# Start-up loads, first normalisation and the hand-over from attention to the branch products: finer waits and reordered work on every engine

A Trainium2 kernel in raw Bass, reviewed for correctness before it was run.

## The reference

~~~python
import jax, jax.numpy as jnp
from jax import lax
import numpy as np
D_MODEL = 2048
BATCH = 1
SEQ = 512
DEPTH = 1
CHUNK = 64
HEAD_DIM = 64
EPS = 1e-5
A_Q_HEADS = 16
A_KV_HEADS = 4
A_GROUP = A_Q_HEADS // A_KV_HEADS
A_WINDOW = 128
A_PREV_CHUNKS = A_WINDOW // CHUNK - 1
A_WIDTH = A_Q_HEADS * HEAD_DIM
A_KV_WIDTH = A_KV_HEADS * HEAD_DIM
B_HEADS = 16
B_PREV_CHUNKS = 8
B_REL_CLIP = 256
B_WIDTH = B_HEADS * HEAD_DIM
IN_WIDTH = A_WIDTH + 2 * A_KV_WIDTH + 3 * B_WIDTH
D_FF = 4 * D_MODEL
NEG_INF = -1e30
kernel_name = "gated_chunk_hybrid_swa_relbias_encoder"
def rms_norm(x, g):
    xf = x.astype(jnp.float32)
    y = xf * lax.rsqrt(jnp.mean(xf * xf, axis=-1, keepdims=True) + EPS)
    return (y * g.astype(jnp.float32)).astype(x.dtype)
def gather_band(k, n_prev):
    b, s, h, d = k.shape
    nc = s // CHUNK
    kc = k.reshape(b, nc, CHUNK, h, d)
    kp = jnp.pad(kc, ((0, 0), (n_prev, 0), (0, 0), (0, 0), (0, 0)))
    band = jnp.stack([kp[:, j:j + nc] for j in range(n_prev + 1)], axis=2)
    return band.reshape(b, nc, (n_prev + 1) * CHUNK, h, d)
def band_valid(nc, n_prev):
    c = np.arange(nc)[:, None]
    j = np.arange((n_prev + 1) * CHUNK)[None, :]
    return jnp.asarray(c - n_prev + j // CHUNK >= 0)
def band_rel(n_prev):
    i = np.arange(CHUNK)[:, None]
    j = np.arange((n_prev + 1) * CHUNK)[None, :]
    return n_prev * CHUNK + i - j
def chunk_band_attention(q, k, v, n_prev, bias, sinks):
    b, s, hk, g, dh = q.shape
    nc = s // CHUNK
    kw = (n_prev + 1) * CHUNK
    qc = q.reshape(b, nc, CHUNK, hk, g, dh)
    kb = gather_band(k, n_prev)
    vb = gather_band(v, n_prev)
    sc = jnp.einsum('bnqhgd,bnkhd->bnhgqk', qc, kb).astype(jnp.float32) * (dh ** -0.5) + bias
    valid = band_valid(nc, n_prev)[None, :, None, None, None, :]
    sc = jnp.where(valid, sc, NEG_INF)
    if sinks is not None:
        sink = jnp.broadcast_to(sinks.astype(jnp.float32)[None, None, :, :, None, None],
                                sc.shape[:-1] + (1,))
        p = jax.nn.softmax(jnp.concatenate([sc, sink], axis=-1), axis=-1)[..., :kw]
    else:
        p = jax.nn.softmax(sc, axis=-1)
    o = jnp.einsum('bnhgqk,bnkhd->bnqhgd', p.astype(v.dtype), vb)
    return o.reshape(b, s, hk * g * dh)
def alibi_bias():
    slopes = (2.0 ** (-8.0 * np.arange(1, A_Q_HEADS + 1) / A_Q_HEADS)).astype(np.float32)
    dist = np.abs(band_rel(A_PREV_CHUNKS)).astype(np.float32)
    bias = -slopes.reshape(A_KV_HEADS, A_GROUP)[:, :, None, None] * dist[None, None]
    return jnp.asarray(bias)
def rel_pos_bias(table):
    idx = np.clip(band_rel(B_PREV_CHUNKS), -B_REL_CLIP, B_REL_CLIP) + B_REL_CLIP
    return table.astype(jnp.float32)[:, idx][:, None]
def setup_inputs(seed: int = 0) -> dict:
    key = jax.random.key(seed)
    ks = jax.random.split(key, 16)
    f32 = jnp.float32
    def w(k, shape, fan_in):
        return jax.random.normal(k, shape, f32) * (fan_in ** -0.5)
    return {
        "x": jax.random.normal(ks[0], (BATCH, SEQ, D_MODEL), f32),
        "norm_mix_g": 1.0 + 0.05 * jax.random.normal(ks[1], (DEPTH, D_MODEL), f32),
        "w_in": w(ks[2], (DEPTH, D_MODEL, IN_WIDTH), D_MODEL),
        "a_sinks": 0.5 * jax.random.normal(ks[3], (DEPTH, A_KV_HEADS, A_GROUP), f32),
        "b_rel_bias": 0.1 * jax.random.normal(ks[4], (DEPTH, B_HEADS, 2 * B_REL_CLIP + 1), f32),
        "w_branch_a": w(ks[5], (DEPTH, A_WIDTH, D_MODEL), A_WIDTH),
        "w_branch_b": w(ks[6], (DEPTH, B_WIDTH, D_MODEL), B_WIDTH),
        "w_gate": w(ks[7], (DEPTH, D_MODEL, 2 * D_MODEL), D_MODEL),
        "w_out": w(ks[8], (DEPTH, D_MODEL, D_MODEL), D_MODEL),
        "norm_mlp_g": 1.0 + 0.05 * jax.random.normal(ks[9], (DEPTH, D_MODEL), f32),
        "w_mlp_in": w(ks[10], (DEPTH, D_MODEL, D_FF), D_MODEL),
        "w_mlp_out": w(ks[11], (DEPTH, D_FF, D_MODEL), D_FF),
        "norm_final_g": 1.0 + 0.05 * jax.random.normal(ks[12], (D_MODEL,), f32),
    }
def reference(x, norm_mix_g, w_in, a_sinks, b_rel_bias, w_branch_a, w_branch_b, w_gate,
              w_out, norm_mlp_g, w_mlp_in, w_mlp_out, norm_final_g):
    b, s, _ = x.shape
    bias_a = alibi_bias()
    h = x
    for l in range(DEPTH):
        xn = rms_norm(h, norm_mix_g[l])
        proj = xn @ w_in[l]
        o1 = A_WIDTH
        o2 = o1 + A_KV_WIDTH
        o3 = o2 + A_KV_WIDTH
        o4 = o3 + B_WIDTH
        o5 = o4 + B_WIDTH
        q_a = proj[..., :o1].reshape(b, s, A_KV_HEADS, A_GROUP, HEAD_DIM)
        k_a = proj[..., o1:o2].reshape(b, s, A_KV_HEADS, HEAD_DIM)
        v_a = proj[..., o2:o3].reshape(b, s, A_KV_HEADS, HEAD_DIM)
        q_b = proj[..., o3:o4].reshape(b, s, B_HEADS, 1, HEAD_DIM)
        k_b = proj[..., o4:o5].reshape(b, s, B_HEADS, HEAD_DIM)
        v_b = proj[..., o5:].reshape(b, s, B_HEADS, HEAD_DIM)
        att_a = chunk_band_attention(q_a, k_a, v_a, A_PREV_CHUNKS, bias_a, a_sinks[l])
        att_b = chunk_band_attention(q_b, k_b, v_b, B_PREV_CHUNKS,
                                     rel_pos_bias(b_rel_bias[l]), None)
        y_a = att_a @ w_branch_a[l]
        y_b = att_b @ w_branch_b[l]
        gates = jax.nn.sigmoid(xn @ w_gate[l])
        merged = gates[..., :D_MODEL] * y_a + gates[..., D_MODEL:] * y_b
        h = h + merged @ w_out[l]
        hn = rms_norm(h, norm_mlp_g[l])
        u = jnp.square(jax.nn.relu(hn @ w_mlp_in[l]))
        h = h + u @ w_mlp_out[l]
    return rms_norm(h, norm_final_g)
_drawn_inputs = setup_inputs
def setup_inputs(seed=0):
    import zlib
    import numpy as np
    out = dict(_drawn_inputs(seed))
    spreads = {}
    factors = {'norm_mix_g': 4.055, 'a_sinks': 52.776, 'b_rel_bias': 8.0, 'norm_mlp_g': 2.921}
    for name, (base, spread) in spreads.items():
        noise = np.random.default_rng([zlib.crc32(name.encode()), seed]).standard_normal(out[name].shape)
        drawn = base * np.exp(spread * noise) if base else spread * noise
        out[name] = __import__('jax').numpy.asarray(drawn.astype(out[name].dtype))
    for name, factor in factors.items():
        out[name] = (out[name] * factor).astype(out[name].dtype)
    return out
~~~

## The kernel before

This version passed the check below.

Parts that the change does not touch are left out, as marked.

~~~python
from contextlib import ExitStack
import numpy as np
import concourse.bass as bass
from concourse import mybir
F32 = mybir.dt.float32
F32R = mybir.dt.float32r
ALU = mybir.AluOpType
ACT = mybir.ActivationFunctionType
AX = mybir.AxisListType
P = 128
D = 2048
SEQ = 512
CHUNK = 64
DH = 64
A_HEADS, A_KV, B_HEADS = 16, 4, 16
HEADS = A_HEADS + B_HEADS
A_WIDTH, A_KVW, B_WIDTH = A_HEADS * DH, A_KV * DH, B_HEADS * DH
REL = 256
D_FF = 4 * D
EPS = 1e-5
MASKED = -1e30
LOWEST = -3.0e38
KB = D // P
TT = SEQ // P
CB = 256
KU = 4
QC = 512
LAND, SPLIT = 4, 2
FC = D_FF // D
CB_CHUNK = D // CB
STRIP = 512
REL_ROW = 640
BLOCKS = ([("k", "a", 0), ("v", "a", 0), ("q", "a", 0), ("q", "a", 1), ("k", "b", 0), ("q", "a", 2),
# ... lines 34 to 40 left out
SCORES_AT = [13 + 2 * k for k in range(16)] + [46, 48, 51, 53, 56, 59, 62, 65, 68, 71, 74, 76, 78, 81, 83, 85]
TURN_AT = [n + 1 for n in SCORES_AT]
PV_AT = [n + 2 for n in SCORES_AT]
# ... lines 44 to 65 left out
PV_BANK = 7
PROBS = sum(n for _, n, _, _, _ in head_tiles(HEADS - 1))
def build(nc, x, w_in, a_sinks, b_rel_bias, w_branch_a, w_branch_b, w_gate, w_out,
          w_mlp_in, w_mlp_out, norm_final_g, norm_gains, identity_in, alibi_in, out):
    rel_rows = nc.dram_tensor("rel_rows", (B_HEADS, REL_ROW), F32, kind="Internal").ap()
    x_tiles = x[0].rearrange("(t p) d -> p t d", p=P)
    out_tiles = out[0].rearrange("(t p) d -> p t d", p=P)
    def rows(w):
# ... lines 74 to 76 left out
    with ExitStack() as ctx:
        def sb(name, shape, dt=F32, into=ctx):
            return into.enter_context(nc.sbuf_tensor(name, shape, dt))
        def sem(name):
            return ctx.enter_context(nc.semaphore(name))
        bank = ctx.enter_context(nc.psum_tensor("bank", [P, 8, 512], F32))
# ... lines 83 to 114 left out
        gain_row = sb("gain_row", [P, D])
        x_tok = stream[:].rearrange("p (t d) -> p t d", t=TT)
        feat = stream[:].rearrange("p (k s) -> p k s", k=KB)
        gate = side[:].rearrange("p (s m b n) -> p s m b n", s=2, m=2, b=2)
        x_again = side[:].rearrange("p (s t n) -> p s t n", s=2, t=TT)
        rms_diagonal = side[:, 3072:3584].rearrange("p (t n) -> p t n", t=TT)
        ones = side[:, 3584:3584 + P]
        scaled = side[:, 2048:4096].rearrange("p (b n) -> p b n", b=4)
        rel_table = side[0:B_HEADS, D:D + REL_ROW]
        relu_z = side[:, 0:1024]
        relu_sq = side[:, 1024:2048]
        def v_part(s, part):
            return v_parts[:, s, :, :, part * DH:(part + 1) * DH].rearrange("p t h d -> p (t h) d")
        def block_parts(c):
            kind, mixer, i = BLOCKS[c]
            if kind == "q" and mixer == "a":
                r = slice((i % 2) * DH, (i % 2 + 1) * DH)
                return scaled[r], q_hi[r], q_lo[r]
            if kind == "q":
                s = slice(2 * (i % 2), 2 * (i % 2) + 2)
                return scaled[:, 0:2, :], q_hi[:, s, :], q_lo[:, s, :]
            s = slot_of(mixer, i)
            if kind == "k":
                return scaled[:, 0:2, :], k_hi[:, s], k_lo[:, s]
            return (scaled[:, 0:2, :].rearrange("p b (t h d) -> p (b t h) d", t=2, h=4),
                    v_part(s, 0), v_part(s, 1))
        x_landed = [sem(f"x_landed{g}") for g in range(4)]
        const_landed = sem("const_landed")
        rel_landed = sem("rel_landed")
        rel_extended = sem("rel_extended")
        rel_stored = sem("rel_stored")
        squared = sem("squared")
        others_squared = sem("others_squared")
        stat_step = sem("stat_step")
        var_ready = sem("var_ready")
        ones_ready = sem("ones_ready")
        root_ready = sem("root_ready")
        diagonal_ready = sem("diagonal_ready")
        row_made = sem("row_made")
        row_ready = sem("row_ready")
        turned = sem("turned")
        norm_hi = sem("norm_hi")
        norm_lo = sem("norm_lo")
        scaled_ready = sem("scaled_ready")
        unit_landed = [sem(f"unit_landed{s}") for s in range(LAND)]
        unit_hi = sem("unit_hi")
        unit_lo = sem("unit_lo")
        unit_used = sem("unit_used")
        proj_hi = sem("proj_hi")
        proj_ready = sem("proj_ready")
        gate_ready = sem("gate_ready")
        strip_landed = [sem("strip_landed0"), sem("strip_landed1")]
# ... lines 167 to 175 left out
        pt_lo_done = sem("pt_lo_done")
        pv_done = sem("pv_done")
        att_lo = sem("att_lo")
        att_ready = sem("att_ready")
# ... lines 180 to 200 left out
        B4 = B3 + 8
        N_BLOCKS1 = len(BLOCKS)
        NBR = D // CB
        SQUARED_X = 4 * 2
        FIRST_PAIRS, PAIRS = (4, 6, 0, 2, 0, 2, 4, 6), (0, 2, 4, 6, 0, 2, 4, 6)
        ROUND = 4 * (TT - 1)
        SPREAD_BANK = 6
# ... lines 208 to 213 left out
        def _(sp):
            def load(b, u, src, width):
                s = u % LAND
                if not (isinstance(b, int) and b == 0):
                    sp.wait_ge(unit_lo, 4 * b + (u - LAND + 1))
                dst = landing[:, s, :].rearrange("p (k n) -> p k n", n=width)
                sp.dma_start(dst, src).then_inc(unit_landed[s], 16)
            def load_block(b, w, col, units=4):
                for u in range(units):
                    load(b, u, w[:, KU * u:KU * (u + 1), bass.ds(col, CB)], CB)
            def strip(h):
                if h >= 2:
                    sp.wait_ge(biased, TT * (h - 1))
                if h < A_HEADS:
                    sp.dma_start(strips[:, h % 2, 0:2 * P], alibi_in[h]).then_inc(strip_landed[h % 2], 16)
                else:
                    if h == A_HEADS:
                        sp.wait_ge(rel_stored, 16)
                    row = bass.AP(rel_rows.tensor, (h - A_HEADS) * REL_ROW, [[1, P], [1, STRIP]])
                    sp.dma_start(strips[:, h % 2, :], row).then_inc(strip_landed[h % 2], 16)
            def load_x(g):
                cols = slice(g * QC, (g + 1) * QC)
                sp.dma_start(x_tok[:, :, cols], x_tiles[:, :, cols]).then_inc(x_landed[g], 16)
            load_x(0)
            n = 0
            for c, (kind, mixer, i) in enumerate(BLOCKS):
                if kind == "g":
                    w, col = wga, (0 if mixer == "a" else D) + i * CB
                else:
                    w, col = win, COL0[kind, mixer] + i * CB
                for u in range(KU):
                    load(c, u, w[:, KU * u:KU * (u + 1), col:col + CB], CB)
                    if c == 0 and u < 3:
                        load_x(u + 1)
                    if c == 0 and u == 3:
                        sp.wait_ge(rel_extended, 1)
                        sp.dma_start(rel_rows, rel_table).then_inc(rel_stored, 16)
                        strip(0)
                        strip(1)
                    if n - 6 in SCORES_AT and SCORES_AT.index(n - 6) + 2 < HEADS:
                        strip(SCORES_AT.index(n - 6) + 2)
                    n += 1
            def load_branches(b, nb):
                for u in range(2):
                    load(b, u, wba[:, KU * u:KU * (u + 1), bass.ds(nb * CB, CB)], CB)
                for u in range(2):
                    load(b, 2 + u, wbb[:, KU * u:KU * (u + 1), bass.ds(nb * CB, CB)], CB)
            with sp.Fori(0, LOOP2) as i:
                for j in range(2):
                    b = i * PER2 + (B2 + 3 * j)
# ... lines 264 to 268 left out
            for q in range(4):
                for u in range(8):
                    cols = slice(q * QC, (q + 1) * QC)
                    load(B3 + 2 * q + u // 4, u % 4, wout[:, 2 * u:2 * u + 2, cols], QC)
                    if u == 5:
                        for r in ((0, 1) if q == 0 else (q + 1,) if q < 3 else ()):
                            if r < 2:
                                sp.wait_ge(merged, NBR)
                            else:
                                sp.wait_ge(tile_added, TT * (r - 1))
                            sp.dma_start(x_again[:, r % 2], x_tiles[:, :, r * QC:(r + 1) * QC])\
                                .then_inc(x2_landed[r % 2], 16)
            def load_up(b, col):
                for j in range(CB_CHUNK):
                    load_block(b + j, wup, col + j * CB)
            def load_down(b, k):
                for q in range(4):
                    for u in range(8):
                        load(b + 2 * q + u // 4, u % 4,
                             wdown[:, bass.ds(k + 2 * u, 2), q * QC:(q + 1) * QC], QC)
            load_up(B4, 0)
            sp.dma_start(gain_row[:], norm_final_g.rearrange("(o d) -> o d", o=1).partition_broadcast(P))\
                .then_inc(gain3_landed, 16)
            with sp.Fori(0, FC - 1) as f:
                load_down(f * 16 + (B4 + 8), f * KB)
                load_up(f * 16 + (B4 + 16), f * D + D)
            last = B4 + 16 * (FC - 1) + 8
            load_down(last, KB * (FC - 1))
            for u in range(8):
                load(last + 8 + u // 4, u % 4, wdown[:, KB * (FC - 1) + 2 * u:KB * (FC - 1) + 2 * u + 2, 3 * QC:], QC)
            for t in range(TT):
                for half in range(2):
                    sp.wait_ge(final_ready, 4 * t + 2 * half + 2)
                    cols = slice(half * D // 2, (half + 1) * D // 2)
                    sp.dma_start(out_tiles[:, t, cols], x_tok[:, t, cols]).then_inc(stored, 16)
            sp.wait_ge(stored, 16 * 2 * TT)
        @block.scalar
        def _(act):
# ... lines 307 to 319 left out
            def rms_to_all(count):
                act.wait_ge(row_made, count)
                nc.scalar.activation(rms_row[:], bank[:, SPREAD_BANK, :], ACT.Copy).then_inc(row_ready, 1)
            def evacuate(c):
                kind, mixer, i = BLOCKS[c]
                act.wait_ge(scaled_ready, c + 1)
# ... lines 326 to 333 left out
                elif mixer == "b" and i:
                    if kind == "k":
                        act.wait_ge(scores_done, A_HEADS + 4 * (i - 1))
                    else:
                        act.wait_ge(pv_done, A_HEADS + 4 * (i - 1))
                src, hi, _ = block_parts(c)
                nc.scalar.activation(hi, src, ACT.Copy).then_inc(proj_hi, 1)
# ... lines 341 to 344 left out
                for t, (_, n, _, _, at) in enumerate(head_tiles(h)):
                    nc.scalar.activation(probs[:, at:at + n], probs[:, at:at + n], ACT.Exp,
                                         bias=neg_max[:, t:t + 1], accum_out=row_sum[:, t:t + 1])\
                        .then_inc(exp_done, 1)
            def turned_probs(h):
                for t, (first, n, bk, col, _) in enumerate(head_tiles(h)):
                    act.wait_ge(pt_done, TT * h + bank_end(h, t))
                    nc.scalar.activation(pt_hi[:, t, first * P:first * P + n], bank[:, bk, col:col + n], ACT.Copy)\
                        .then_inc(pt_hi_done, 1)
            def attended(h):
                act.wait_ge(pv_done, h + 1)
                o = (h % 2) * DH
                if h >= 2:
                    act.wait_ge(att_ready, h - 1)
                nc.scalar.activation(from_v_lo[o:o + DH, :], bank[DH:P, PV_BANK, :], ACT.Copy)\
                    .then_inc(att_lo, 1)
            def stage(n):
                if n in PV_AT:
                    attended(PV_AT.index(n))
                if n in SCORES_AT:
                    exponentials(SCORES_AT.index(n))
                if n in TURN_AT:
                    turned_probs(TURN_AT.index(n))
                if n % KU == KU - 1:
                    evacuate(n // KU)
            act.dma_start(identity[:], identity_in).then_inc(const_landed, 16)
            act.dma_start(gains[:], norm_gains).then_inc(const_landed, 16)
            act.dma_start(rel_table[:, 0:REL + P], b_rel_bias[0, :, REL - P + 1:2 * REL + 1]).then_inc(rel_landed, 16)
            act.dma_start(sinks[:], a_sinks.rearrange("o k g -> o (k g)").partition_broadcast(P))\
                .then_inc(const_landed, 16)
            split(0, 0)
            act.wait_ge(const_landed, 48)
            for i in range(KB):
                norm_block(i, 0, xn_hi)
                g = i // 4
                if i % 4 == 1:
                    act.wait_ge(x_landed[g], 16)
                    for t in (0, 1):
                        k = 2 * g + t
                        if k >= 4:
                            act.wait_ge(squared, k - 3)
                        nc.scalar.activation(pt_hi[:, k % 4, :], x_tok[:, t, g * QC:(g + 1) * QC], ACT.Square,
                                             accum_out=squares[:, t, g:g + 1]).then_inc(squared, 1)
                if i % 4 == 3:
                    split((g + 1) // 4, (g + 1) % 4)
            roots(0, TT, 1)
            rms_to_all(1)
            for n in range(KU + 1, UNITS1):
                split(n // 4, n % 4)
                stage(n - 2)
            split(B2, 0)
            stage(UNITS1 - 2)
            act.wait_ge(scores_done, HEADS)
            def outputs_hi(groups):
                for g in groups:
                    if g == KB // 2 - 1:
                        act.wait_ge(att_ready, HEADS)
                    nc.scalar.activation(at_hi[:, 2 * g:2 * g + 2, :], feat[:, 2 * g:2 * g + 2, :], ACT.Copy)\
                        .then_inc(at_hi_done, 1)
            outputs_hi(range(4))
            split(B2, 1)
            attended(HEADS - 1)
            evacuate(N_BLOCKS1 - 1)
            outputs_hi(range(4, KB // 2))
            def gates(s, m, nb):
                act.wait_ge(scaled_ready, 2 * nb + (m + 1 + N_BLOCKS1 - 4))
                nc.scalar.activation(gate[:, s, m], gate[:, s, m], ACT.Sigmoid).then_inc(gate_ready, 1)
            with act.Fori(0, LOOP2) as i:
                for j in range(2):
                    b = i * PER2 + (B2 + 3 * j)
                    nb = i * 2 + j
                    if j == 1:
                        split(b, 0)
                        split(b, 1)
                        gates(0, 1, nb + 1)
                    split(b, 2)
                    split(b, 3)
                    for u in range(4):
                        split(b + 1, u)
                    split(b + 2, 0)
                    split(b + 2, 1)
                    gates(j, 0, nb + 2)
                    split(b + 2, 2)
                    split(b + 2, 3)
                split(i * PER2 + (B2 + PER2), 0)
                split(i * PER2 + (B2 + PER2), 1)
                gates(1, 1, i * 2 + 3)
# ... lines 432 to 443 left out
            def sum_squares(q, t):
                unused = at_lo[:, TT * q + t, :]
                nc.scalar.activation(unused, x_tok[:, t, q * QC:(q + 1) * QC], ACT.Square,
                                     accum_out=squares[:, t, q:q + 1]).then_inc(squared, 1)
            def out_quarter(b, first_tile, prev, extra=None):
# ... lines 449 to 492 left out
            with act.Fori(0, FC - 1) as f:
                down(f * 16 + (B4 + 8), f * CB_CHUNK)
                up(f * 16 + (B4 + 16), f * CB_CHUNK + CB_CHUNK, False)
            last = B4 + 16 * (FC - 1) + 8
            tiles_before = 4 * TT + 4 * TT * (FC - 1)
            for q in range(5):
                for u in range(8):
                    split(last + 2 * q + u // 4, u % 4)
                    if q == 0 and u == 1:
                        hidden(CB_CHUNK - 1, CB_CHUNK * FC - 1)
# ... lines 503 to 510 left out
        def _(dve):
# ... lines 512 to 533 left out
            def to_rows(t_inverse):
                shape = [P, TT, P]
                nc.vector.tensor_tensor(rms_diagonal, identity[:].unsqueeze(1).broadcast_to(shape),
                                        t_inverse.unsqueeze(2).broadcast_to(shape), ALU.mult)\
                    .then_inc(diagonal_ready, 1)
            def norm_block(i, second, x_hi, x_lo):
# ... lines 540 to 543 left out
            def by_token(blocks):
                return rms_row[:].unsqueeze(1).broadcast_to([P, blocks, SEQ])
            def scale(dst, t, g, inverse, gain, done):
                cols = slice(g * QC, (g + 1) * QC)
                nc.vector.scalar_tensor_tensor(out=dst[:, cols], in0=x_tok[:, t, cols], scalar=inverse,
                                               in1=gain[:, cols], op0=ALU.mult, op1=ALU.mult).then_inc(done, 1)
            def scale_block(c):
                kind, mixer, i = BLOCKS[c]
                dve.wait_ge(unit_used, KU * (c + 1))
# ... lines 553 to 555 left out
                pair = bank[:, 2 * (c % 2):2 * (c % 2) + 2, :]
                if ready_count(c - 1) and (kind != "g" or i == 1):
                    dve.wait_ge(proj_ready, ready_count(c - 1))
                if kind == "g":
# ... lines 560 to 562 left out
                elif kind == "v":
                    ins = nc.vector.tensor_tensor(
                        scaled[:, 0:2, :].rearrange("p b (t n) -> p (b t) n", t=2),
                        pair.rearrange("p b (t n) -> p (b t) n", t=2),
                        stat[:, 5, :].unsqueeze(2).broadcast_to([P, TT, CB]), ALU.mult)
                elif mixer == "b":
                    ins = nc.vector.scalar_tensor_tensor(out=scaled[:, 0:2, :], in0=pair, scalar=DH ** -0.5,
# ... lines 570 to 607 left out
                o = (h % 2) * DH
                nc.vector.tensor_tensor(feat[o:o + DH, h // 2, :], bank[0:DH, PV_BANK, :],
                                        from_v_lo[o:o + DH, :], ALU.add).then_inc(att_ready, 1)
            sum_steps = [0]
            def normalise(h):
                dve.wait_ge(exp_done, TT * (h + 1))
                if h < A_HEADS:
                    sum_steps[0] += 1
                    nc.vector.tensor_tensor(row_max[:], row_sum[:], sink_exp[:], ALU.add).then_inc(sum_step, 1)
                    dve.wait_ge(sum_step, sum_steps[0])
                sum_steps[0] += 1
                nc.vector.reciprocal(row_inv[:], row_max[:] if h < A_HEADS else row_sum[:]).then_inc(sum_step, 1)
                dve.wait_ge(sum_step, sum_steps[0])
                for t, (_, n, _, _, at) in enumerate(head_tiles(h)):
                    nc.vector.tensor_scalar(probs[:, at:at + n], probs[:, at:at + n], row_inv[:, t:t + 1], None,
                                            ALU.mult).then_inc(probs_ready, 1)
            def turned_probs(h):
                for t, (first, n, bk, col, _) in enumerate(head_tiles(h)):
                    dve.wait_ge(pt_hi_done, TT * h + bank_end(h, t))
                    nc.vector.tensor_tensor(pt_lo[:, t, first * P:first * P + n], bank[:, bk, col:col + n],
                                            pt_hi[:, t, first * P:first * P + n].bitcast(F32), ALU.subtract)\
                        .then_inc(pt_lo_done, 1)
            nc.vector.memset(ones, 1.0).then_inc(ones_ready, 1)
            dve.wait_ge(rel_landed, 16)
            last = REL + P
            nc.vector.tensor_copy(rel_table[:, last:REL_ROW],
                                  rel_table[:, last - 1:last].broadcast_to([B_HEADS, REL_ROW - last]))\
                .then_inc(rel_extended, 1)
            split(0, 0)
            dve.wait_ge(const_landed, 48)
            for i in range(KB):
                norm_block(i, 0, xn_hi, xn_lo)
                g = i // 4
                if i % 4 == 1:
                    dve.wait_ge(x_landed[g], 16)
                    for t in (2, 3):
                        k = 2 * g + t - 2
                        if k >= 2:
                            dve.wait_ge(others_squared, k - 1)
                        part = x_tok[:, t, g * QC:(g + 1) * QC]
                        nc.vector.tensor_tensor_reduce(
                            out=probs[:, (k % 2) * QC:(k % 2 + 1) * QC], in0=part, in1=part, scale=1.0, scalar=0.0,
                            op0=ALU.mult, op1=ALU.add, accum_out=squares[:, t, g:g + 1]).then_inc(others_squared, 1)
                if i % 4 == 3:
                    split((g + 1) // 4, (g + 1) % 4)
            dve.wait_ge(others_squared, 8)
            to_rows(inverse_rms(0, TT, SQUARED_X, 1))
            for n in range(KU + 1, UNITS1 + 1):
                m = n - 2
                head = SCORES_AT.index(m) if m in SCORES_AT else None
                if head is not None:
                    biased_scores(head)
                split(n // 4, n % 4)
                if m in TURN_AT:
                    turned_probs(TURN_AT.index(m))
                if m in PV_AT:
                    attended(PV_AT.index(m))
                if head is not None:
                    normalise(head)
                if m % KU == KU - 1:
                    scale_block(m // KU)
                if m % KU == 0:
                    block_lo(m // KU - 1)
            split(B2, 1)
            scale_block(N_BLOCKS1 - 1)
            dve.wait_ge(pv_done, HEADS)
            for g in range(KB // 2):
                if g == 2:
                    attended(HEADS - 1)
                dve.wait_ge(at_hi_done, g + 1)
                nc.vector.tensor_tensor(at_lo[:, 2 * g:2 * g + 2, :], feat[:, 2 * g:2 * g + 2, :],
                                        at_hi[:, 2 * g:2 * g + 2, :].bitcast(F32), ALU.subtract)\
                    .then_inc(at_lo_done, 1)
            def scaled_a(b, s, nb):
                dve.wait_ge(unit_used, 4 * b + 2)
                dve.wait_ge(gate_ready, 2 * nb + 2)
                nc.vector.tensor_tensor(feat[:, bass.ds(2 * nb, 2), :], gate[:, s, 0], bank[:, 0:2, :], ALU.mult)\
                    .then_inc(branch_a, 1)
            def merge_b(b, s, nb):
                dve.wait_ge(unit_used, 4 * b + 4)
                nc.vector.tensor_tensor(gate[:, s, 1], gate[:, s, 1], bank[:, 2:4, :], ALU.mult)\
                    .then_inc(branch_b, 1)
                dve.wait_ge(branch_a, nb + 1)
                dve.wait_ge(branch_b, nb + 1)
                nc.vector.tensor_tensor(feat[:, bass.ds(2 * nb, 2), :], feat[:, bass.ds(2 * nb, 2), :],
                                        gate[:, s, 1], ALU.add).then_inc(merged, 1)
            def gate_logits(b, s, m, nb):
                dve.wait_ge(unit_used, 4 * b + 4)
                dve.wait_ge(merged, nb - 1)
                nc.vector.tensor_tensor(gate[:, s, m], bank[:, 2 * m:2 * m + 2, :], by_token(2), ALU.mult)\
                    .then_inc(scaled_ready, 1)
            with dve.Fori(0, LOOP2) as i:
                for j in range(2):
# ... lines 701 to 748 left out
            def add_tile(q, t):
                dst = x_tok[:, t, q * QC:(q + 1) * QC]
                nc.vector.tensor_tensor(dst, dst, bank[:, quad_of(False, q) + t, :], ALU.add)\
                    .then_inc(tile_added, 1)
            def residual3(q):
                dve.wait_ge(x2_landed[q % 2], 16 * (q // 2 + 1))
                for t in range(TT):
                    tile_complete(t, TT, (TT - 1) * q, B3 + 2 * q)
                    nc.vector.tensor_tensor(x_tok[:, t, q * QC:(q + 1) * QC], x_again[:, q % 2, t, :],
                                            bank[:, quad_of(True, q) + t, :], ALU.add).then_inc(tile_added, 1)
            for q in range(4):
# ... lines 760 to 812 left out
            with dve.Fori(0, FC - 1) as f:
                down(f * 16 + (B4 + 8), f * CB_CHUNK, f * ROUND + ROUND)
                up(f * 16 + (B4 + 16), f * CB_CHUNK + CB_CHUNK, False, f * ROUND + ROUND)
            last = B4 + 16 * (FC - 1) + 8
            before = ROUND * FC
            down(last, CB_CHUNK * (FC - 1), before)
            def finish(t, gs, c):
                for g in gs:
                    scale(x_tok[:, t, :], t, g, c, gain_row, final_ready)
            for u in range(8):
                split(last + 8 + u // 4, u % 4)
                if u == 1:
                    for t in (0, 1):
                        tile_complete(t, 2, before + 3 * (TT - 1), last + 6)
                        add_tile(3, t)
                if u == 2:
# ... lines 829 to 832 left out
            for t in (2, 3):
                tile_complete(t - 2, 2, before + 3 * (TT - 1) + 1, last + 8)
                add_tile(3, t)
            c = inverse_rms(2, 4, SQUARED_X + 16 + 16, 4)
            for t in (2, 3):
                finish(t, range(4), c[:, t - 2:t - 1])
        @block.tensor
        def _(pe):
            def product(dst, a_hi, a_lo, b_hi, b_lo, start, stop, **kw):
                nc.tensor.matmul(dst, a_hi, b_hi, start=start, stop=False, **kw)
                nc.tensor.matmul(dst, a_hi, b_lo, start=False, stop=False, **kw)
                return nc.tensor.matmul(dst, a_lo, b_hi, start=False, stop=stop, **kw)
            def turn(i, second):
                for t in range(TT):
                    ins = nc.tensor.transpose(bank[:, turned_bank(i, second), t * P:(t + 1) * P],
                                              x_tok[:, t, i * P:(i + 1) * P], identity[:])
                ins.then_inc(turned, 1)
            def spread_rms(second):
                pe.wait_ge(ones_ready, second + 1)
                pe.wait_ge(diagonal_ready, second + 1)
                nc.tensor.matmul(bank[:, SPREAD_BANK, :], ones, rms_diagonal.rearrange("p t n -> p (t n)"),
                                 start=True, stop=True).then_inc(row_made, 1)
            def turn_x(i):
                if i % 4 == 0:
                    pe.wait_ge(x_landed[i // 4], 16)
                if i >= 6:
                    pe.wait_ge(norm_lo, i - 5)
                turn(i, 0)
            def first_block():
                for u in range(KU):
                    pe.wait_ge(unit_lo, u + 1)
                    s = u % SPLIT
                    wh = w_hi[:, s, :].rearrange("p (k n) -> p k n", n=CB)
                    wl = w_lo[:, s, :].rearrange("p (k n) -> p k n", n=CB)
                    for k in range(KU):
                        i = KU * u + k
                        if i + 3 < KB:
                            turn_x(i + 3)
                        pe.wait_ge(norm_lo, i + 1)
                        for nb in range(2):
                            cols = slice(nb * P, (nb + 1) * P)
                            ins = product(bank[:, nb, :], wh[:, k, cols], wl[:, k, cols], xn_hi[:, i, :],
                                          xn_lo[:, i, :], i == 0, i == KB - 1)
                    ins.then_inc(unit_used, 1)
            def features(b, u, pair, k0, first, last, x_hi, x_lo):
                pe.wait_ge(unit_lo, 4 * b + (u + 1))
                s = u % SPLIT
                wh = w_hi[:, s, :].rearrange("p (k n) -> p k n", n=CB)
                wl = w_lo[:, s, :].rearrange("p (k n) -> p k n", n=CB)
                for nb in range(2):
                    for k in range(KU):
                        cols = slice(nb * P, (nb + 1) * P)
                        ins = product(bank[:, pair + nb, :], wh[:, k, cols], wl[:, k, cols],
                                      x_hi[:, k0 + k, :], x_lo[:, k0 + k, :],
                                      first and k == 0, last and k == KU - 1)
                ins.then_inc(unit_used, 1)
            def values(b, u, pair):
# ... lines 890 to 893 left out
                for k in range(KU):
                    for t in range(TT):
                        cols = slice(t * P, (t + 1) * P)
                        kb = KU * u + k
                        dst = bank[:, pair + t // 2, (t % 2) * CB:(t % 2 + 1) * CB]
# ... lines 899 to 901 left out
            def scores(h):
                mixer, g = ("a", h // 4) if h < A_HEADS else ("b", (h - A_HEADS) // 4)
                hh = h % 4
                if h:
                    pe.wait_ge(pt_lo_done, TT * h)
                pe.wait_ge(proj_ready, max(ready_count(block_no(kind, mixer, g if kind == "q" or mixer == "b" else 0))
                                           for kind in "qk"))
                if mixer == "a":
# ... lines 910 to 913 left out
                for t, (first, n, bk, col, _) in enumerate(head_tiles(h)):
                    qs, ks = slice(t * P, (t + 1) * P), slice(first * P, first * P + n)
                    ins = product(bank[:, bk, col:col + n], q_hi[r:r + DH, qb, qs], q_lo[r:r + DH, qb, qs],
                                  k_hi[r:r + DH, s, kb, ks], k_lo[r:r + DH, s, kb, ks], True, True)
                ins.then_inc(scores_done, 1)
            def turn_probs(h):
                for t, (_, n, bk, col, at) in enumerate(head_tiles(h)):
                    pe.wait_ge(probs_ready, TT * h + t + 1)
                    for k in range(n // P):
                        ins = nc.tensor.transpose(bank[:, bk, col + k * P:col + (k + 1) * P],
                                                  probs[:, at + k * P:at + (k + 1) * P], identity[:])
                    ins.then_inc(pt_done, 1)
            def times_v(h):
                mixer, g = ("a", 0) if h < A_HEADS else ("b", (h - A_HEADS) // 4)
                head = h // 4 if h < A_HEADS else h % 4
                s = slot_of(mixer, g)
                pe.wait_ge(proj_ready, ready_count(block_no("v", mixer, g)))
                pe.wait_ge(pt_lo_done, TT * (h + 1))
                if h:
                    pe.wait_ge(att_ready, h)
                for j in range(TT):
                    last = min(j + 2, TT) if h < A_HEADS else TT
                    dst = bank[:, PV_BANK, j * P:last * P].rearrange("p (t q) -> p t q", q=P)
                    for part in (pt_hi, pt_lo):
                        ins = nc.tensor.matmul(dst, v_parts[:, s, j, head, :],
                                               part[:, j:last, j * P:(j + 1) * P],
                                               start=j == 0 and part is pt_hi,
                                               stop=j == TT - 1 and part is pt_lo, skip_group_check=True)
                ins.then_inc(pv_done, 1)
            pe.wait_ge(const_landed, 48)
            for i in range(3):
                turn_x(i)
            first_block()
            spread_rms(0)
            for n in range(KU, UNITS1):
                c, u = n // KU, n % KU
                kind, _, _ = BLOCKS[c]
                if u == 0 and c >= 2:
                    pe.wait_ge(scaled_ready, c - 1)
                if kind == "v":
                    values(c, u, 2 * (c % 2))
                else:
                    features(c, u, 2 * (c % 2), KU * u, u == 0, u == KU - 1, xn_hi, xn_lo)
                if n in PV_AT:
                    times_v(PV_AT.index(n))
                if n in SCORES_AT:
                    scores(SCORES_AT.index(n))
                if n in TURN_AT:
                    turn_probs(TURN_AT.index(n))
            def branches(b, nb):
                pe.wait_ge(scaled_ready, 2 * nb + (N_BLOCKS1 - 1))
                for u in range(2):
                    pe.wait_ge(at_lo_done, 2 * u + 2)
                    features(b, u, 0, KU * u, u == 0, u == 1, at_hi, at_lo)
                pe.wait_ge(scaled_ready, 2 * nb + N_BLOCKS1)
                for u in range(2):
                    pe.wait_ge(at_lo_done, 2 * u + 6)
# ... lines 971 to 989 left out
            def quarter(b, first_bank, before, x_hi, x_lo, ready=None, tiles=range(TT), after=None):
                for u in range(8):
                    pe.wait_ge(unit_lo, 4 * b + (u + 1))
                    s = u % SPLIT
                    wh = w_hi[:, s, :].rearrange("p (k n) -> p k n", n=QC)
                    wl = w_lo[:, s, :].rearrange("p (k n) -> p k n", n=QC)
                    if ready is not None:
                        ready(u)
                    for k in range(2):
                        kb = 2 * u + k
                        for t in tiles:
                            if kb == 0:
                                before(t)
                            cols = slice(t * P, (t + 1) * P)
                            ins = product(bank[:, first_bank + t, :], x_hi[:, kb, cols], x_lo[:, kb, cols],
                                          wh[:, k, :], wl[:, k, :], kb == 0, kb == KB - 1)
# ... lines 1006 to 1010 left out
            def before3(q):
                def wait(t):
                    if q == 0 and t == 0:
                        pe.wait_ge(att_ready, HEADS)
                    if q == 1 and t == 0:
                        pe.wait_ge(branch_b, NBR)
# ... lines 1017 to 1060 left out
            with pe.Fori(0, FC - 1) as f:
                tiles = f * (4 * TT) + 4 * TT
                down(f * 16 + (B4 + 8), f * CB_CHUNK, tiles)
                up(f * 16 + (B4 + 16), f * CB_CHUNK + CB_CHUNK, tiles)
            last = B4 + 16 * (FC - 1) + 8
            down(last, CB_CHUNK * (FC - 1), 4 * TT * FC, range(3))
            def before_last(t):
                pe.wait_ge(tile_added, 4 * TT * FC + TT + t + 1)
            quarter(last + 6, quad_of(False, 3), before_last, xn_hi, xn_lo, None, (0, 1))
            quarter(last + 8, quad_of(False, 3), before_last, xn_hi, xn_lo, None, (2, 3))
def last_scores_before_q(mixer, i):
    if mixer == "a":
        return 4 * (i - 1) if i >= 2 else 0
    return A_HEADS if i == 0 else A_HEADS if i == 1 else A_HEADS + 4 * (i - 1)
_INS = ["x", "w_in", "a_sinks", "b_rel_bias", "w_branch_a", "w_branch_b", "w_gate",
# ... lines 1076 to 1084 left out
def kernel(**inputs):
# ... lines 1086 to 1092 left out
    for name in [*_INS, *others]:
        a = np.ascontiguousarray(others[name] if name in others else inputs[name])
        arrays[f"in_{name}"] = a
        args.append(nc.dram_tensor(f"in_{name}", a.shape, _mybir.dt.from_np(a.dtype), kind="ExternalInput").ap())
    args.append(nc.dram_tensor("out_0", (1, SEQ, D), F32, kind="ExternalOutput").ap())
# ... lines 1098 to 1101 left out
~~~

## The change

The change shortens the start of the kernel and the seam between the projection/attention phase and the branch phase. The first quarter of x arrives in two half-width DMAs so that the tensor engine can transpose blocks 0 and 1 early. The sinks get their own semaphore, and the first weight split and the bias-table extension move behind the first normalised blocks. Block evacuation on the scalar engine runs one unit later, and at the seam the `at_hi`/`at_lo` splits start before the last attention head and the last gate block are finished.

~~~diff
--- before.py
+++ after.py
@@ -139,8 +139,9 @@
             return (scaled[:, 0:2, :].rearrange("p b (t h d) -> p (b t h) d", t=2, h=4),
                     v_part(s, 0), v_part(s, 1))
         x_landed = [sem(f"x_landed{g}") for g in range(4)]
         const_landed = sem("const_landed")
+        sinks_landed = sem("sinks_landed")
         rel_landed = sem("rel_landed")
         rel_extended = sem("rel_extended")
         rel_stored = sem("rel_stored")
         squared = sem("squared")
@@ -233,9 +234,10 @@
                     sp.dma_start(strips[:, h % 2, :], row).then_inc(strip_landed[h % 2], 16)
             def load_x(g):
                 cols = slice(g * QC, (g + 1) * QC)
                 sp.dma_start(x_tok[:, :, cols], x_tiles[:, :, cols]).then_inc(x_landed[g], 16)
-            load_x(0)
+            for half in (slice(0, QC // 2), slice(QC // 2, QC)):
+                sp.dma_start(x_tok[:, :, half], x_tiles[:, :, half]).then_inc(x_landed[0], 16)
             n = 0
             for c, (kind, mixer, i) in enumerate(BLOCKS):
                 if kind == "g":
                     w, col = wga, (0 if mixer == "a" else D) + i * CB
@@ -364,22 +366,23 @@
                 if n in SCORES_AT:
                     exponentials(SCORES_AT.index(n))
                 if n in TURN_AT:
                     turned_probs(TURN_AT.index(n))
-                if n % KU == KU - 1:
-                    evacuate(n // KU)
+                if n % KU == 0:
+                    evacuate(n // KU - 1)
             act.dma_start(identity[:], identity_in).then_inc(const_landed, 16)
             act.dma_start(gains[:], norm_gains).then_inc(const_landed, 16)
             act.dma_start(rel_table[:, 0:REL + P], b_rel_bias[0, :, REL - P + 1:2 * REL + 1]).then_inc(rel_landed, 16)
             act.dma_start(sinks[:], a_sinks.rearrange("o k g -> o (k g)").partition_broadcast(P))\
-                .then_inc(const_landed, 16)
-            split(0, 0)
-            act.wait_ge(const_landed, 48)
+                .then_inc(sinks_landed, 16)
+            act.wait_ge(const_landed, 32)
             for i in range(KB):
                 norm_block(i, 0, xn_hi)
                 g = i // 4
+                if i == 0:
+                    split(0, 0)
                 if i % 4 == 1:
-                    act.wait_ge(x_landed[g], 16)
+                    act.wait_ge(x_landed[g], 16 if g else 32)
                     for t in (0, 1):
                         k = 2 * g + t
                         if k >= 4:
                             act.wait_ge(squared, k - 3)
@@ -388,8 +391,9 @@
                 if i % 4 == 3:
                     split((g + 1) // 4, (g + 1) % 4)
             roots(0, TT, 1)
             rms_to_all(1)
+            act.wait_ge(sinks_landed, 16)
             for n in range(KU + 1, UNITS1):
                 split(n // 4, n % 4)
                 stage(n - 2)
             split(B2, 0)
@@ -403,10 +407,10 @@
                         .then_inc(at_hi_done, 1)
             outputs_hi(range(4))
             split(B2, 1)
             attended(HEADS - 1)
+            outputs_hi(range(4, KB // 2))
             evacuate(N_BLOCKS1 - 1)
-            outputs_hi(range(4, KB // 2))
             def gates(s, m, nb):
                 act.wait_ge(scaled_ready, 2 * nb + (m + 1 + N_BLOCKS1 - 4))
                 nc.scalar.activation(gate[:, s, m], gate[:, s, m], ACT.Sigmoid).then_inc(gate_ready, 1)
             with act.Fori(0, LOOP2) as i:
@@ -627,20 +631,22 @@
                     nc.vector.tensor_tensor(pt_lo[:, t, first * P:first * P + n], bank[:, bk, col:col + n],
                                             pt_hi[:, t, first * P:first * P + n].bitcast(F32), ALU.subtract)\
                         .then_inc(pt_lo_done, 1)
             nc.vector.memset(ones, 1.0).then_inc(ones_ready, 1)
-            dve.wait_ge(rel_landed, 16)
-            last = REL + P
-            nc.vector.tensor_copy(rel_table[:, last:REL_ROW],
-                                  rel_table[:, last - 1:last].broadcast_to([B_HEADS, REL_ROW - last]))\
-                .then_inc(rel_extended, 1)
-            split(0, 0)
-            dve.wait_ge(const_landed, 48)
+            dve.wait_ge(const_landed, 32)
             for i in range(KB):
                 norm_block(i, 0, xn_hi, xn_lo)
                 g = i // 4
+                if i == 0:
+                    split(0, 0)
+                if i == 2:
+                    dve.wait_ge(rel_landed, 16)
+                    last = REL + P
+                    nc.vector.tensor_copy(rel_table[:, last:REL_ROW],
+                                          rel_table[:, last - 1:last].broadcast_to([B_HEADS, REL_ROW - last]))\
+                        .then_inc(rel_extended, 1)
                 if i % 4 == 1:
-                    dve.wait_ge(x_landed[g], 16)
+                    dve.wait_ge(x_landed[g], 16 if g else 32)
                     for t in (2, 3):
                         k = 2 * g + t - 2
                         if k >= 2:
                             dve.wait_ge(others_squared, k - 1)
@@ -650,8 +656,9 @@
                             op0=ALU.mult, op1=ALU.add, accum_out=squares[:, t, g:g + 1]).then_inc(others_squared, 1)
                 if i % 4 == 3:
                     split((g + 1) // 4, (g + 1) % 4)
             dve.wait_ge(others_squared, 8)
+            dve.wait_ge(sinks_landed, 16)
             to_rows(inverse_rms(0, TT, SQUARED_X, 1))
             for n in range(KU + 1, UNITS1 + 1):
                 m = n - 2
                 head = SCORES_AT.index(m) if m in SCORES_AT else None
@@ -668,13 +675,16 @@
                     scale_block(m // KU)
                 if m % KU == 0:
                     block_lo(m // KU - 1)
             split(B2, 1)
-            scale_block(N_BLOCKS1 - 1)
-            dve.wait_ge(pv_done, HEADS)
             for g in range(KB // 2):
+                if g == 0:
+                    dve.wait_ge(pv_done, HEADS - 4)
                 if g == 2:
+                    dve.wait_ge(pv_done, HEADS)
+                if g == 4:
                     attended(HEADS - 1)
+                    scale_block(N_BLOCKS1 - 1)
                 dve.wait_ge(at_hi_done, g + 1)
                 nc.vector.tensor_tensor(at_lo[:, 2 * g:2 * g + 2, :], feat[:, 2 * g:2 * g + 2, :],
                                         at_hi[:, 2 * g:2 * g + 2, :].bitcast(F32), ALU.subtract)\
                     .then_inc(at_lo_done, 1)
@@ -852,10 +862,10 @@
                 pe.wait_ge(diagonal_ready, second + 1)
                 nc.tensor.matmul(bank[:, SPREAD_BANK, :], ones, rms_diagonal.rearrange("p t n -> p (t n)"),
                                  start=True, stop=True).then_inc(row_made, 1)
             def turn_x(i):
-                if i % 4 == 0:
-                    pe.wait_ge(x_landed[i // 4], 16)
+                if i % 4 == 0 or i == 2:
+                    pe.wait_ge(x_landed[i // 4], 32 if i == 2 else 16)
                 if i >= 6:
                     pe.wait_ge(norm_lo, i - 5)
                 turn(i, 0)
             def first_block():
@@ -939,9 +949,9 @@
                                                part[:, j:last, j * P:(j + 1) * P],
                                                start=j == 0 and part is pt_hi,
                                                stop=j == TT - 1 and part is pt_lo, skip_group_check=True)
                 ins.then_inc(pv_done, 1)
-            pe.wait_ge(const_landed, 48)
+            pe.wait_ge(const_landed, 32)
             for i in range(3):
                 turn_x(i)
             first_block()
             spread_rms(0)
~~~

## The check

The check is the build for the chip, then a run in the instruction-level simulator with its race detector on. The run must end, and the outputs must be finite and agree with the reference within bounds. The ways it can end:

A. it passes
B. a data race: two accesses to the same memory (SBUF, PSUM or DRAM) that nothing orders, a PSUM bank conflict among them
C. a semaphore race: a wait that different increments can meet, or an increment or clear that is not ordered with a wait and can change what the wait sees
D. deadlock or hang: instructions wait on each other for ever, whether the build finds the cycle, the simulator stops, or the run times out
E. NaN or inf turns up in an output or on the way
F. wrong values: finite, but they differ from the reference by more than the check allows
G. a read of memory that was never written or still holds another tile's data, or an access out of bounds
H. the build refuses the kernel: no space, an operand or instruction that the hardware rules do not allow, or a check of the builder such as low-precision accumulation
I. the chip stops the program with an error

## The review, before the run

**Least trusted: `x_landed[0]`.** SP now issues two DMAs back to back, for columns 0:256 and 256:512, each with `.then_inc(x_landed[0], 16)`. Nothing separates them, so both are in flight on one semaphore.

The waits are 32 on ACT and DVE (`16 if g else 32`). On PE they are 16 for block 0 and 32 for block 2 (`32 if i == 2 else 16`). The column arithmetic is right: blocks 0 and 1 read columns 0:256, and blocks 2 and 3 read 256:512.

The waits for 32 are the full total and are safe. The wait for 16 is not. The Trainium skill's DMA page says that the 16 counts come from engines finishing independently, and that two in-flight DMAs sharing a semaphore can satisfy the first threshold with a mixture. Eight counts from each half make 16 while half of block 0's rows are missing. `turn(0, 0)` and `turn(1, 0)` would then read `x_tok` unordered with the first DMA.

Issue order on SP does not order completion. For x, the weight units and the strips, the old code kept one semaphore per in-flight load: `x_landed{g}`, `unit_landed{s}`, `strip_landed0/1`. This change itself gives sinks a separate semaphore. A detector that asks which increments can meet a wait should object here, very early in the run.

**`const_landed`/`sinks_landed`.** Identity plus gains total 32, and all three engines wait for 32. Sinks are one DMA of 16, awaited by ACT and DVE before the head loop. Safe.

**Start-up order.** PE transposes blocks 0 to 2 before it needs `unit_lo`, so ACT and DVE can finish `norm_block(0)` before `split(0, 0)`. SP issues units 0 to 3 and all of x before `sp.wait_ge(rel_extended, 1)`. DVE reaches the table copy at i == 2 without needing any later load. No cycle. The table shares `side` with `scaled`; the wait protecting that reuse must be in lines not shown, and it is unchanged.

**Evacuation one unit later.** `evacuate(n // KU - 1)` at n = 4, 8, …, 84 gives blocks 0 to 20, and block 21 follows by hand; none is lost or repeated. Take block 2. ACT runs `split` for unit 14, which needs only unit 12 used, then `evacuate(2)` at stage 12. DVE runs `block_lo(2)` at m = 12, and PE wants it for the scores at unit 13, after that unit's features. DVE already ran a head's bias step before `block_lo` at the same m, so ACT gains no new circular wait.

**Seam.** DVE runs `attended(HEADS - 1)` at g == 4, after four `at_hi` groups. ACT's own `attended` follows `split(B2, 1)`, which needs unit 87 used. ACT's group 7 waits `att_ready` 32, which DVE supplies at g == 4. `scale_block(21)` precedes DVE's wait for `at_hi` group 5, and ACT's last evacuation waits for it. PE holds banks 2 and 3 until `scaled_ready` 22. No cycle or bank conflict.

**Second doubt: `pv_done, HEADS - 4`.** By size, `at_lo` (8192 floats) looks like the two `v_parts` slots (2048 each) plus `pt_hi` and `pt_lo`; the allocation is not shown. Groups 0 and 1 cover exactly 2048. They are safe only if those are the V slot of heads 24 to 27. The evacuation waits show that the B groups alternate over two slots, with B group 1 reusing A's. If the first slot instead belongs to heads 28 to 31, `times_v(31)` races with DVE's write. The threshold and the two-group cut fit a deliberate choice of the free slot.

Numerics, shapes and dtypes are unchanged.

Chances: A 20%, B 13%, C 58%, D 3%, E 1%, F 2%, G 2%, H 0.5%, I 0.5%.

Forecast: C

## The result

The version failed with a semaphore race.

~~~text
SemaphoreRace: PE (I-5783) waits for semaphore $100 x_landed0 >= 16, which can be met by SP (I-52) (incremented it to 16) and also by SP (I-53) (incremented it to 32): on hardware the wait may pass after either.
~~~

## The repair

A later version passed the same check. Against the failing version:

~~~diff
--- before.py
+++ after.py
@@ -134,18 +134,19 @@
                 s = slice(2 * (i % 2), 2 * (i % 2) + 2)
                 return scaled[:, 0:2, :], q_hi[:, s, :], q_lo[:, s, :]
             s = slot_of(mixer, i)
             if kind == "k":
                 return scaled[:, 0:2, :], k_hi[:, s], k_lo[:, s]
             return (scaled[:, 0:2, :].rearrange("p b (t h d) -> p (b t h) d", t=2, h=4),
                     v_part(s, 0), v_part(s, 1))
         x_landed = [sem(f"x_landed{g}") for g in range(4)]
         const_landed = sem("const_landed")
+        x_start_landed = sem("x_start_landed")
         sinks_landed = sem("sinks_landed")
         rel_landed = sem("rel_landed")
         rel_extended = sem("rel_extended")
         rel_stored = sem("rel_stored")
         squared = sem("squared")
         others_squared = sem("others_squared")
         stat_step = sem("stat_step")
         var_ready = sem("var_ready")
         ones_ready = sem("ones_ready")
@@ -229,20 +230,21 @@
                     sp.dma_start(strips[:, h % 2, 0:2 * P], alibi_in[h]).then_inc(strip_landed[h % 2], 16)
                 else:
                     if h == A_HEADS:
                         sp.wait_ge(rel_stored, 16)
                     row = bass.AP(rel_rows.tensor, (h - A_HEADS) * REL_ROW, [[1, P], [1, STRIP]])
                     sp.dma_start(strips[:, h % 2, :], row).then_inc(strip_landed[h % 2], 16)
             def load_x(g):
                 cols = slice(g * QC, (g + 1) * QC)
                 sp.dma_start(x_tok[:, :, cols], x_tiles[:, :, cols]).then_inc(x_landed[g], 16)
-            for half in (slice(0, QC // 2), slice(QC // 2, QC)):
-                sp.dma_start(x_tok[:, :, half], x_tiles[:, :, half]).then_inc(x_landed[0], 16)
+            first, second = slice(0, QC // 2), slice(QC // 2, QC)
+            sp.dma_start(x_tok[:, :, first], x_tiles[:, :, first]).then_inc(x_start_landed, 16)
+            sp.dma_start(x_tok[:, :, second], x_tiles[:, :, second]).then_inc(x_landed[0], 16)
             n = 0
             for c, (kind, mixer, i) in enumerate(BLOCKS):
                 if kind == "g":
                     w, col = wga, (0 if mixer == "a" else D) + i * CB
                 else:
                     w, col = win, COL0[kind, mixer] + i * CB
                 for u in range(KU):
                     load(c, u, w[:, KU * u:KU * (u + 1), col:col + CB], CB)
                     if c == 0 and u < 3:
@@ -375,19 +377,20 @@
             act.dma_start(sinks[:], a_sinks.rearrange("o k g -> o (k g)").partition_broadcast(P))\
                 .then_inc(sinks_landed, 16)
             act.wait_ge(const_landed, 32)
             for i in range(KB):
                 norm_block(i, 0, xn_hi)
                 g = i // 4
                 if i == 0:
                     split(0, 0)
                 if i % 4 == 1:
-                    act.wait_ge(x_landed[g], 16 if g else 32)
+                    act.wait_ge(x_start_landed, 16)
+                    act.wait_ge(x_landed[g], 16)
                     for t in (0, 1):
                         k = 2 * g + t
                         if k >= 4:
                             act.wait_ge(squared, k - 3)
                         nc.scalar.activation(pt_hi[:, k % 4, :], x_tok[:, t, g * QC:(g + 1) * QC], ACT.Square,
                                              accum_out=squares[:, t, g:g + 1]).then_inc(squared, 1)
                 if i % 4 == 3:
                     split((g + 1) // 4, (g + 1) % 4)
             roots(0, TT, 1)
@@ -639,19 +642,20 @@
                 if i == 0:
                     split(0, 0)
                 if i == 2:
                     dve.wait_ge(rel_landed, 16)
                     last = REL + P
                     nc.vector.tensor_copy(rel_table[:, last:REL_ROW],
                                           rel_table[:, last - 1:last].broadcast_to([B_HEADS, REL_ROW - last]))\
                         .then_inc(rel_extended, 1)
                 if i % 4 == 1:
-                    dve.wait_ge(x_landed[g], 16 if g else 32)
+                    dve.wait_ge(x_start_landed, 16)
+                    dve.wait_ge(x_landed[g], 16)
                     for t in (2, 3):
                         k = 2 * g + t - 2
                         if k >= 2:
                             dve.wait_ge(others_squared, k - 1)
                         part = x_tok[:, t, g * QC:(g + 1) * QC]
                         nc.vector.tensor_tensor_reduce(
                             out=probs[:, (k % 2) * QC:(k % 2 + 1) * QC], in0=part, in1=part, scale=1.0, scalar=0.0,
                             op0=ALU.mult, op1=ALU.add, accum_out=squares[:, t, g:g + 1]).then_inc(others_squared, 1)
                 if i % 4 == 3:
@@ -857,20 +861,22 @@
                     ins = nc.tensor.transpose(bank[:, turned_bank(i, second), t * P:(t + 1) * P],
                                               x_tok[:, t, i * P:(i + 1) * P], identity[:])
                 ins.then_inc(turned, 1)
             def spread_rms(second):
                 pe.wait_ge(ones_ready, second + 1)
                 pe.wait_ge(diagonal_ready, second + 1)
                 nc.tensor.matmul(bank[:, SPREAD_BANK, :], ones, rms_diagonal.rearrange("p t n -> p (t n)"),
                                  start=True, stop=True).then_inc(row_made, 1)
             def turn_x(i):
-                if i % 4 == 0 or i == 2:
-                    pe.wait_ge(x_landed[i // 4], 32 if i == 2 else 16)
+                if i == 0:
+                    pe.wait_ge(x_start_landed, 16)
+                elif i % 4 == 0 or i == 2:
+                    pe.wait_ge(x_landed[i // 4], 16)
                 if i >= 6:
                     pe.wait_ge(norm_lo, i - 5)
                 turn(i, 0)
             def first_block():
                 for u in range(KU):
                     pe.wait_ge(unit_lo, u + 1)
                     s = u % SPLIT
                     wh = w_hi[:, s, :].rearrange("p (k n) -> p k n", n=CB)
                     wl = w_lo[:, s, :].rearrange("p (k n) -> p k n", n=CB)
~~~

## Which parts matter

Each of these was run through the same check:

- only the part of the repair at lines 143 to 143 (from `sinks_landed = sem("sinks_landed")`) of the failing version: failed with a semaphore race, as before
- the repair without its part at lines 238 to 239 (from `for half in (slice(0, QC // 2), slice(QC // 2, QC)):`) of the failing version: deadlocked ("DeadlockException: Deadlock detected! / simulate(): machine quiescent with 46 timeline(s) still parked — deadlock: /   core 0 I-1324: parked on SemWait { wait: SyncWait { sync_type: semaphore, id: 119, ant_name: Some("turned"), wait_mode: sem_ge_imm, wait_value: Some(1), wait_reg: None }, receive_overhead_ns: 8 }")
- the repair without its part at lines 384 to 384 (from `act.wait_ge(x_landed[g], 16 if g else 32)`) of the failing version: deadlocked ("DeadlockException: Deadlock detected! / simulate(): machine quiescent with 55 timeline(s) still parked — deadlock: /   core 0 I-1330: parked on DeviceAcquire { device: Engine { engine: Activation, component: WAIT_STAGE }, role: OTHER, parts: DeviceParts { mask: 65535, mode: 0 } }")
- the repair without its part at lines 648 to 648 (from `dve.wait_ge(x_landed[g], 16 if g else 32)`) of the failing version: deadlocked ("DeadlockException: Deadlock detected! / simulate(): machine quiescent with 49 timeline(s) still parked — deadlock: /   core 0 I-1348: parked on SemWait { wait: SyncWait { sync_type: semaphore, id: 119, ant_name: Some("turned"), wait_mode: sem_ge_imm, wait_value: Some(7), wait_reg: None }, receive_overhead_ns: 8 }")
- the repair without its part at lines 866 to 867 (from `if i % 4 == 0 or i == 2:`) of the failing version: deadlocked ("DeadlockException: Deadlock detected! / simulate(): machine quiescent with 51 timeline(s) still parked — deadlock: /   core 0 I-1334: parked on SemWait { wait: SyncWait { sync_type: semaphore, id: 119, ant_name: Some("turned"), wait_mode: sem_ge_imm, wait_value: Some(3), wait_reg: None }, receive_overhead_ns: 8 }")

## Why

**The fault.** SP starts two DMAs back to back, and both raise the same semaphore:

`for half in (slice(0, QC // 2), slice(QC // 2, QC)):`
`sp.dma_start(x_tok[:, :, half], x_tiles[:, :, half]).then_inc(x_landed[0], 16)`

No wait on SP lies between them, so both can be in flight together. The other loads into `x_tok` go through `load_x(u + 1)` with u below 3, which uses `x_landed[1]` to `x_landed[3]`. So in the code shown these two DMAs are the only increments of `x_landed0`, and its total is 32.

On PE, `turn_x(0)` reaches `pe.wait_ge(x_landed[i // 4], 32 if i == 2 else 16)` and waits for 16. The author's reading of 16 is "columns 0:256 have landed". Nothing on SP makes the first DMA complete before the second, so either one can be the increment that satisfies the wait.

The tool says exactly this: the wait "can be met by SP (I-52) (incremented it to 16) and also by SP (I-53) (incremented it to 32)". By the totals 16 and 32, those are the two halves. `turn(0, 0)` and `turn(1, 0)` then read `x_tok` columns 0:256 with no assurance that they are there.

The waits for 32 on ACT, on DVE and in `turn_x(2)` ask for the full total. They need both DMAs, and the message does not name them.

**The repair.** The first half now raises `x_start_landed` and the second raises `x_landed[0]`, 16 each. `turn_x(0)` waits for `x_start_landed` 16, and `turn_x(2)` for `x_landed[0]` 16. Each wait can be met by one DMA only. This cures the fault rather than silencing it, and it keeps the early start on blocks 0 and 1.

The partial runs show that the edits belong together:

- The declaration alone leaves both increments and the wait as they were, and the race stays.
- Without the new DMA lines, nothing raises `x_start_landed`. PE stops at block 0, and an instruction stays parked on `turned` 1.
- Without the ACT or the DVE edit, that engine waits for 32 on a semaphore that now ends at 16. In the DVE case `norm_lo` stops at 2. PE has turned blocks 0 to 5 when it meets `pe.wait_ge(norm_lo, i + 1)` for 3, which fits the parked wait for `turned` 7.
- Without the `turn_x` edit, block 2 waits for 32. Two blocks have been turned, and a wait for `turned` 3 is parked.

**Unrelated lines.** The separate `sinks_landed`, the later `evacuate`, the moved `split(0, 0)` and bias-table copy, and the reordering at the seam are all untouched by the repair. The repaired version passes with them.

**Not settled.** ACT and DVE each gained a new `x_start_landed` wait in the same part as the lowered count, and the two were not run apart. Those waits may be implied already by the waits on `turned`, since the body of `norm_block` is not printed. A smaller cure would be to make `turn_x(0)` wait for 32, or to restore the single `load_x(0)` with every wait on `x_landed[0]` back at 16. Both give up the early start, and neither was run.

## On a chip

Yes, it can do harm. The Trainium skill's DMA page says that each of the up to 16 engines a DMA uses raises the semaphore on its own. It also reports stale partitions on trn2 when two in-flight DMAs shared one semaphore, so here a count of 16 could come from eight engines that finished both halves, and PE would transpose rows of x that have not arrived, with wrong results and no error; no chip run is shown.

## The review in hindsight

The forecast was right, and the place it trusted least is the one the tool named. The step that decided it was counting both increments of `x_landed[0]` against each wait: 32 is the full total and safe, while 16 is a partial total with both DMAs in flight. The line "Issue order on SP does not order completion" closed off the usual excuse. The comparison with `unit_landed{s}` and `strip_landed0/1` showed the habit the change had broken.

The second doubt, `pv_done, HEADS - 4`, was left open because the allocation is left out. The repaired version keeps that line and passes, so the check finds no race there. The review gave B as a whole 13 percent, which was fair with the layout unseen.

The result and the runs show no flaw in the argument. The 20 percent kept for a pass was generous for a wait whose count two unordered DMAs can visibly meet.

## What to carry to other kernels

When one load is split into several DMAs so that a consumer can start early, give each piece its own semaphore. With several DMAs in flight on one semaphore, a wait for less than the full total of them all does not say which DMA has landed. After moving an increment to another semaphore, revisit every wait on the old one: in the runs above that moved the increment, each wait left at 32 became a deadlock.
